# A change to a kernel

A Trainium2 kernel in raw Bass. Each change is traced through the code before it is run; then its result is given, and at the end why.

## The inputs

From the reference program:

~~~python
D_MODEL = 1024
BATCH = 1
SEQ = 1024
DEPTH = 1
SSM_WIDTH = D_MODEL // 2
SSM_GROUP = 16
SSM_GROUPS = SSM_WIDTH // SSM_GROUP
SSM_STATE = 64
SSM_CHUNK_MAX = 512
DT_MIN = 1e-3
DT_MAX = 1e-1
ATTN_HEADS = 8
HEAD_DIM = 64
ATTN_WIDTH = ATTN_HEADS * HEAD_DIM
IDX_HEADS = 8
IDX_DIM = 64
IDX_SCALE = (IDX_HEADS * IDX_DIM) ** -0.5
TOPK_MAX = 256
Q_BLOCK = 128
RMS_EPS = 1e-6
IN_WIDTHS = (
    SSM_WIDTH,
    SSM_WIDTH,
    ATTN_WIDTH,
    HEAD_DIM,
    HEAD_DIM,
    ATTN_WIDTH,
    IDX_HEADS * IDX_DIM,
    IDX_DIM,
    IDX_HEADS,
    D_MODEL,
    D_MODEL,
)
IN_COLS = sum(IN_WIDTHS)
IN_SPLITS = tuple(int(s) for s in np.cumsum(IN_WIDTHS)[:-1])
D_MIX = 2 * D_MODEL
D_ATT = D_MIX // 2
ATT_HEAD_DIM = 64
ATT_HEADS = D_ATT // ATT_HEAD_DIM
ATT_STEPS = 128
DILATIONS = (1, 4, 16)
D_SSM = D_MIX - D_ATT
SSM_HEAD_DIM = 64
SSM_HEADS = D_SSM // SSM_HEAD_DIM
SSM_GROUPS_2 = 2
SSM_STATE_2 = 128
CONV_WIDTH = 4
CHUNK = 128
NORM_EPS = 1e-5
def setup_inputs(seed=0):
    out = dict(first_inputs(seed))
    for name, value in second_inputs(seed + 1).items():
        if name != "x":
            out[name + "_2"] = value
    return out
def setup_inputs(seed=0):
    import zlib
    import numpy as np
    out = dict(_drawn_inputs(seed))
    spreads = {}
    factors = {'norm_g': 8.0,
     'b_mod': 8.0,
     'a_re': 64.0,
     'a_im': 64.0,
     'b_re': 64.0,
     'b_im': 64.0,
     'c_re': 64.0,
     'c_im': 64.0,
     'log_dt': 64.0,
     'b_glu': 50.274,
     'conv_b_2': 3.46,
     'ln_b_2': 2.676}
    for name, (base, spread) in spreads.items():
        noise = np.random.default_rng([zlib.crc32(name.encode()), seed]).standard_normal(out[name].shape)
        drawn = base * np.exp(spread * noise) if base else spread * noise
        out[name] = __import__('jax').numpy.asarray(drawn.astype(out[name].dtype))
    for name, factor in factors.items():
        out[name] = (out[name] * factor).astype(out[name].dtype)
    return out
~~~

## The kernel

This version passes the check below. Parts that the changes do not touch are left out, as marked.

~~~python
from contextlib import ExitStack
import numpy as np
# ... lines 3 to 8 stand in the diff
P = 128
SEQ = 1024
D = 1024
KD = D // P
NT = SEQ // P
LOADW = 4096
BANK = 512
SSM_W = 512
PAIRS = 16
PG = 16
SUB = 4
# ... lines 20 to 22 left out
DH = 64
# ... lines 24 to 61 left out
LOADS = weight_plan()
def unit_plan():
# ... lines 64 to 67 left out
    units, first = [], {}
    for name in LOADS:
        first[name] = len(units)
# ... lines 71 to 76 stand in the diff
def unit_bank(u):
# ... lines 78 to 83 left out
def layer_kernel(nc, x, loads, params, consts, rows, alibi, out, x2_dram):
    ctx = ExitStack()
    with ctx:
        def sb(name, shape):
            return ctx.enter_context(nc.sbuf_tensor(name, shape, F32))
        def sem(name):
            return ctx.enter_context(nc.semaphore(name))
        W = sb("W", [P, 2, LOADW])
        hT = sb("hT", [P, KD, SEQ])
        arena = sb("arena", [P, 31744])
        pk = sb("pk", [P, NPARAM])
        ck = sb("ck", [P, NCONST])
        small = sb("small", [P, 2816])
        ps = ctx.enter_context(nc.psum_tensor("ps", [P, 8, BANK], F32))
        def area(a, n, pattern=None, **k):
            v = arena[:, a:a + n]
            return v.rearrange(pattern, **k) if pattern else v
        def par(name):
            return pk[:, PARAMS[name]]
# ... lines 103 to 108 stand in the diff
            return v.rearrange(pattern, **k) if pattern else v
        ident, tri, ones = con("ident"), con("tri"), con("ones")
        XR0 = area(11776, 8192, "p (t d) -> p t d", t=NT)
        SC = area(0, 4608)
        qiT = area(4608, 4096, "p (f t) -> p f t", f=4)
        yaT = qiT
        qT1 = qiT
# ... lines 116 to 121 stand in the diff
        mT = area(11776, 8192, "p (f t) -> p f t", f=KD)
        zaT = area(19968, 4096, "p (f t) -> p f t", f=4)
        ybT = zaT
        zbT = area(24064, 4096, "p (f t) -> p f t", f=4)
        relu_sl = [area(24064 + 1024 * s, 1024) for s in range(2)]
        tmp = [area(28160 + 512 * s, 512) for s in range(4)]
# ... lines 128 to 140 left out
        Z = area(0, 8192, "p (t d) -> p t d", t=NT)
        xs = area(8192, 8192, "p (t d) -> p t d", t=NT)
        mixS = area(8192, 8192, "p (f t) -> p f t", f=KD)
# ... lines 144 to 158 left out
        YA = area(0, 8192, "p (t d) -> p t d", t=NT)
# ... lines 160 to 166 stand in the diff
        nlog = area(30720, 1024)
        res = area(0, 8192, "p (t d) -> p t d", t=NT)
# ... lines 169 to 171 left out
                   pt=[area(30208 + 512 * s, 512) for s in range(2)])
# ... lines 173 to 178 stand in the diff
        sc1 = little(8)
# ... lines 180 to 195 left out
        s_w = [sem(f"weights_loaded{i}") for i in range(2)]
        s_par = sem("params_loaded")
        s_x = sem("x_loaded")
        s_unit = sem("unit_multiplied")
        s_free = sem("unit_evacuated")
# ... lines 201 to 206 stand in the diff
        s_root = sem("root_ready")
# ... lines 208 to 224 left out
        s_hout = sem("states_ready")
# ... lines 226 to 231 stand in the diff
        s_gate = sem("gate_ready")
# ... lines 233 to 235 left out
        s_ht2 = sem("second_hT_written")
# ... lines 237 to 252 left out
        s_nrm = {n: [sem(f"{n}_{w}") for w in ("squares", "mean", "root", "scaled", "transposed", "placed")]
                 for n in ("ssm", "att")}
        s_alibi = sem("alibi_loaded")
        s_zs = sem("pair_gate_ready")
        s_ln = [sem(f"layernorm_{w}") for w in ("sum", "mean", "squares", "var", "root", "row")]
        s_out = sem("output_stored")
        s_att = [{w: sem(f"att{b}_{w}") for w in ("scores", "biased", "exp", "transposed", "copied", "weighted",
                                                  "read", "yT", "yT_used")} for b in (1, 2)]
        block = ctx.enter_context(nc.Block())
        def unit_end(name):
            n = LOADS.index(name)
            return FIRST[LOADS[n + 1]] if n + 1 < len(LOADS) else len(UNITS)
# ... lines 265 to 293 left out
        def _(pool):
            chain = [0]
            def link(ins):
                chain[0] += 1
                ins.then_inc(s_g, 1)
# ... lines 299 to 307 stand in the diff
                t1, t2 = (area(31368 + 64 * n, 64, "p (g q) -> p g q", g=BATCH_PAIRS) for n in range(2))
                cr = par("cr").rearrange("p (g q) -> p g q", g=PAIRS)[:, gs, :]
                ci = par("ci").rearrange("p (g q) -> p g q", g=PAIRS)[:, gs, :]
                if b:
                    pool.wait_ge(s_yps, b)
                for k in range(5):
# ... lines 314 to 317 left out
                    for half in range(2):
                        rows_, cols = slice(64 * half, 64 * half + 64), slice(PG * half, PG * half + PG)
# ... lines 320 to 324 left out
                    for half in range(2):
                        rows_, cols = slice(64 * half, 64 * half + 64), slice(PG * half, PG * half + PG)
# ... lines 327 to 335 left out
                link(mult(turn, con("step").unsqueeze(1).to_broadcast([P, BATCH_PAIRS, NCH]),
                          frac[:, gs].unsqueeze(2).to_broadcast([P, BATCH_PAIRS, NCH])))
                link(nc.gpsimd.tensor_scalar(sinT, cosT, ROUND, None, ALU.add))
# ... lines 339 to 362 stand in the diff
            pool.wait_ge(s_att[0]["scores"], 64)
            pool.wait_ge(s_att[0]["yT"], NT)
            pool.wait_ge(s_att[0]["yT_used"], NT)
            nc.gpsimd.dma_start(bgate, rows[0]).then_inc(s_row, 16)
# ... lines 367 to 372 stand in the diff
                link(mult(tmp[i % 4], tmp[i % 4], gate[:, cols]))
                nc.gpsimd.tensor_tensor(XR[:, i % 8, cols], XR[:, i % 8, cols], tmp[i % 4], ALU.add).then_inc(s_comb, 1)
# ... lines 375 to 399 stand in the diff
            pool.wait_ge(s_out, 16 * NT)
        @block.tensor
# ... lines 402 to 472 stand in the diff
                    unit(u)
            def turn_tiles(src, made, read, count0=0):
                for n in range(16):
                    k, half = n // 2, n % 2
                    if n >= 4:
                        pe.wait_ge(read, n - 3)
# ... lines 479 to 481 left out
                    last.then_inc(made, 1)
            def attention(sems, items, groups, q_of, k_of, v_of, tiles, extra=None):
# ... lines 484 to 489 left out
                        pe.wait_ge(sems["read"], outer - 1)
# ... lines 491 to 495 left out
                for n in range(len(items) + 1):
# ... lines 497 to 506 left out
                    if n >= 1:
                        pe.wait_ge(sems["exp"], n)
                        for g, b0, nb in groups[n - 1]:
# ... lines 510 to 515 left out
                            last.then_inc(sems["transposed"], 1)
# ... lines 517 to 524 left out
            for n in range(4):
                units(f"mod{n}")
            pe.wait_ge(s_xn, NT)
            turn_tiles(XR0, s_xt, s_ht)
# ... lines 529 to 550 stand in the diff
                pe.wait_ge(s_bhg, 2 * (b + 1))
# ... lines 552 to 573 left out
                for g in range(BATCH_PAIRS):
                    o = ps[:, 4 + g // 2, (g % 2) * NCH:(g % 2 + 1) * NCH]
                    mm(o, TP[:, g, :], U[:, BATCH_PAIRS * b + g, :], start=True, stop=False)
                    for r in range(2):
# ... lines 578 to 584 stand in the diff
            pe.wait_ge(s_comb, 8)
            units("ao")
            units("q")
            units("zb")
            pe.wait_ge(s_free, unit_end("zb"))
            pe.wait_ge(s_ysm, 4)
            def y_turn(n):
                if n >= 10 and (n - 10) % 8 == 0 or n == 65:
                    i = min((n - 10) // 8, 7) if n != 65 else 7
                    pe.wait_ge(s_att[0]["read"], i + 1)
                    if i >= 2:
                        pe.wait_ge(s_att[0]["yT_used"], i - 1)
                    for j in range(4):
# ... lines 598 to 608 stand in the diff
            units("gb0")
            units("gb1")
            units("bo")
            units("gate0")
            units("gate1")
            pe.wait_ge(s_comb, 40)
            units("out0")
            units("out1")
            pe.wait_ge(s_x2, NT)
            turn_tiles(XR, s_xt2, s_ht2)
            pe.wait_ge(s_ht2, 16)
            units("dt")
            def turn_channels(ct):
                pe.wait_ge(s_silu, ct + 1)
                src = cxs[ct % 2] if ct < 8 else BTf[:, ct - 8, :]
# ... lines 624 to 653 left out
            for m in range(16):
# ... lines 655 to 664 left out
                mm(ps[:, 5, :], Btok[:, c, g, :], xgd[:, 0:512], start=True, stop=True).then_inc(s_yd, 1)
            pe.wait_ge(s_yo, 16)
            pe.wait_ge(s_nrm["ssm"][3], NT)
            turn_tiles(Z, s_nrm["ssm"][4], s_nrm["ssm"][5])
            pe.wait_ge(s_nrm["ssm"][5], 16)
            units("pair0")
            def next_pair(n):
                j, step = n // 16 + 1, n % 16
                if j < 8 and step in PAIR_UNIT_STEPS:
# ... lines 674 to 681 stand in the diff
            turn_tiles(YA, s_nrm["att"][4], s_nrm["att"][5])
            pe.wait_ge(s_nrm["att"][5], 16)
# ... lines 684 to 686 left out
        def _(act):
            A = nc.scalar.activation
            chain = [0]
            def link(ins):
                chain[0] += 1
                ins.then_inc(s_a, 1)
                act.wait_ge(s_a, chain[0])
            def evac(u):
                name, i = UNITS[u]
                act.wait_ge(s_unit, u + 1)
                bank = ps[:, unit_bank(u), :]
                half = slice((i % 2) * 512, (i % 2) * 512 + 512)
                if name[:3] == "mod":
# ... lines 700 to 706 stand in the diff
                elif name == "qi":
                    last = A(qiT[:, i // 2, half], bank, ACT.Copy)
                elif name == "xa":
# ... lines 710 to 743 left out
                elif name in ("zs0", "zs1"):
                    last = A(Z[:, i, int(name[2]) * 512:int(name[2]) * 512 + 512], bank, ACT.Silu)
                elif name[:4] == "pair":
# ... lines 747 to 766 stand in the diff
                    evac(u)
            def squares(src, sem_, junk):
                for t in range(NT):
                    last = A(junk(t), src[:, t, :], ACT.Square, accum_out=ss[:, t:t + 1])
# ... lines 771 to 776 stand in the diff
                        keys = P * (items[n][2] + 1)
                        act.wait_ge(sems["biased"], n + 1)
                        t = tiles["sbuf"][n % 2][:, 0:keys]
                        outer, inner = items[n][0], items[n][1]
                        if outer >= 2 and inner == 0:
                            act.wait_ge(sems["read"], outer - 1)
                        A(t, t, ACT.Exp, bias=mneg4[:, n % 4:n % 4 + 1], scale=-1.0,
                          accum_out=den[:, (outer % 2) * 8 + inner:(outer % 2) * 8 + inner + 1]).then_inc(sems["exp"], 1)
# ... lines 785 to 787 left out
            A(csil, par("c"), ACT.Silu).then_inc(s_csil, 1)
# ... lines 789 to 792 left out
            A(dts, par("ldt"), ACT.Exp).then_inc(s_prm, 1)
# ... lines 794 to 796 left out
            evacs("qi")
            act.wait_ge(s_prv, 1)
            A(r1, ard, ACT.Exp)
# ... lines 800 to 806 stand in the diff
                if n >= 2:
                    act.wait_ge(s_ixa, n - 1)
# ... lines 809 to 814 stand in the diff
                A(cosT, cosT, ACT.Sin, scale=-SIN_SCALE, bias=half_pi)
                A(sinT, sinT, ACT.Sin, scale=SIN_SCALE).then_inc(s_trig, 1)
# ... lines 817 to 821 left out
                A(TP.rearrange("p g m -> p (g m)"), ps[:, 6, :], ACT.Copy).then_inc(s_ste, 1)
# ... lines 823 to 825 left out
                for j in range(4):
                    for s in range(SUB):
                        dst = yaT[32 * j:32 * j + 32, b, :].rearrange("p (c s) -> p s c", s=SUB)[:, s, :]
# ... lines 829 to 839 left out
            act.wait_ge(s_att[0]["yT_used"], 8)
# ... lines 841 to 843 left out
            act.wait_ge(s_att[0]["yT"], 8)
            evacs("gate0")
            evacs("gate1")
            act.wait_ge(s_comb, 40)
            evacs("out0")
            evacs("out1")
            act.wait_ge(s_comb, 56)
            squares(XR, s_ssq, lambda t: hT[:, t, :])
            act.wait_ge(s_mean, 2)
# ... lines 853 to 859 stand in the diff
            A(aexp, par("alog"), ACT.Exp)
            A(dtv, dtv, ACT.Ln, bias=1.0).then_inc(s_dta, 1)
            def activate(ct):
# ... lines 863 to 865 left out
                dst = cxs[ct % 2] if ct < 8 else (BTf[:, ct - 8, :] if ct < 10 else CTf[:, ct - 10, :])
                A(dst, acc[ct % 2], ACT.Silu, bias=par("convb")[:, ct:ct + 1]).then_inc(s_silu, 1)
# ... lines 868 to 888 left out
# ... lines 889 to 894 stand in the diff
# ... lines 895 to 897 left out
            attention(s_att[1], items2, groups2, at2, next_pair)
            act.wait_ge(s_att[1]["read"], 16)
# ... lines 900 to 905 stand in the diff
# ... lines 906 to 913 left out
        def _(dve):
            chain = [0]
            V = nc.vector
            def link(ins):
                chain[0] += 1
                ins.then_inc(s_v, 1)
                dve.wait_ge(s_v, chain[0])
            def mult(o, a, b):
                return V.tensor_tensor(o, a, b, ALU.mult)
# ... lines 923 to 1022 left out
            for r in range(2):
# ... lines 1024 to 1029 stand in the diff
                    keys = P * (i + 1)
# ... lines 1031 to 1034 left out
                    else:
                        dve.wait_ge(s_ixa, n)
                        V.scalar_tensor_tensor(sc_at(i), relu_sl[n % 2][:, 0:keys], w, sc_at(i), ALU.mult,
                                               ALU.add).then_inc(s_ixa, 1)
# ... lines 1039 to 1045 left out
            for b in range(4):
# ... lines 1047 to 1050 left out
                for s in range(SUB):
# ... lines 1052 to 1054 left out
                    for r in range(2):
                        mult(t1, bb[:, r, gs], er)
                        link(mult(t2, bb[:, 1 - r, gs], ei))
                        for half in range(2):
                            rows_, cols = slice(64 * half, 64 * half + 64), slice(PG * half, PG * half + PG)
# ... lines 1060 to 1088 left out
                V.tensor_tensor(gr, by_pair(rot_a), by_pair(rot_b), ALU.subtract).then_inc(s_hout, 1)
                dve.wait_ge(s_yps, b + 1)
                for g in range(BATCH_PAIRS):
                    q = BATCH_PAIRS * b + g
# ... lines 1093 to 1098 stand in the diff
                    link(V.match_replace(sc_at(i), mx, sc_at(i), TAKEN))
                V.tensor_scalar(sc_at(i), sc_at(i), TAKEN_LIMIT, BIG, ALU.is_gt, ALU.mult).then_inc(s_mask, 1)
            dve.wait_ge(s_mask, 6)
            dve.wait_ge(s_comb, 24)
            def close1(i, o, r):
                if i >= 2:
                    dve.wait_ge(s_att[0]["yT"], i - 1)
                y = ytile[:, (i % 2) * 512:(i % 2) * 512 + 512]
                mult(y.rearrange("p (a d) -> p a d", a=8), o, r).then_inc(s_att[0]["read"], 1)
                if i >= 1:
# ... lines 1109 to 1116 stand in the diff
            dve.wait_ge(s_row, 32)
            V.tensor_tensor(gate, gate, bgate, ALU.add).then_inc(s_gate, 1)
            norm_scale((s_ssq, 2), s_mean, (s_root, 2), RMS_EPS)
            for t in range(NT):
                V.scalar_tensor_tensor(XR[:, t, :], XR[:, t, :], rs[:, t:t + 1], frow, ALU.mult, ALU.mult)\
# ... lines 1122 to 1128 stand in the diff
            link(V.tensor_tensor(by_chunk(dtr), by_chunk(dtr), par("dtb").unsqueeze(1).to_broadcast([P, NT, 16]),
                                 ALU.add))
# ... lines 1131 to 1136 left out
            def place(ct):
                dve.wait_ge(s_ct, ct + 1)
                src = ps[:, 4 + 2 * (ct % 2):6 + 2 * (ct % 2), :].rearrange("p a (t c) -> p (a t) c", t=4)
                dst = xs[:, :, ct * P:(ct + 1) * P] if ct < 8 else Btok[:, :, ct - 8, :]
# ... lines 1141 to 1163 left out
            for m in range(16):
# ... lines 1165 to 1187 left out
                z_ = Z[:, c, g * 512:g * 512 + 512]
                mult(z_, z_, y)
                H = hst[:, g * 512:g * 512 + 512]
# ... lines 1191 to 1205 stand in the diff
                t = TB[h % 2]
                if it[1] == 0:
                    link(V.scalar_tensor_tensor(t, dist, SLOPES[h], nlog, ALU.mult, ALU.add))
                return t[:, 896 - P * i:1024]
            def close2(h, o, r):
# ... lines 1211 to 1221 stand in the diff
                j = int(name[2])
                dve.wait_ge(s_unit, u + 1)
                v = res[:, 2 * i:2 * i + 2, j * 256:(j + 1) * 256]
                V.scalar_tensor_tensor(v, v, ALPHA, ps[:, unit_bank(u), :].rearrange("p (t c) -> p t c", t=2),
                                       ALU.mult, ALU.add).then_inc(s_free, 1)
# ... lines 1227 to 1229 left out
            V.tensor_scalar(rs, ss, 1.0 / D, NORM_EPS, ALU.mult, ALU.add).then_inc(s_ln[3], 1)
# ... lines 1231 to 1240 left out
    def tiles(w, cols=None):
# ... lines 1242 to 1251 left out
    q2, k2, v2, z2, zs2, xbc2, dt2 = np.split(w_in2, np.cumsum([1024, 1024, 1024, 1024, 1024, 1536]), axis=1)
    made = {
        "small": np.concatenate([at["k"], at["k"], at["ki"], at["ki"], at["v"], at["wi"]], axis=1),
        "qi": at["qi"], "xa": at["xa"], "za": at["za"], "q": at["q"], "zb": at["zb"],
        "glu": a["w_glu"][0], "ao": a["w_a_o"][0], "bo": a["w_b_o"][0], "dt": dt2}
# ... lines 1257 to 1259 left out
        cols = slice(512 * n, 512 * n + 512)
# ... lines 1261 to 1265 left out
        cols = slice(128 * j, 128 * j + 128)
# ... lines 1267 to 1324 left out
~~~

## The check

Each version is built for the chip and then run in the instruction-level simulator with its race detector on. The run must end, and the outputs must be finite and agree with the reference within bounds. A version can fail by a data race, a semaphore race, a deadlock, NaN or inf, wrong values, a read of memory that it has not written, or a refusal by the build. The simulator fills memory that was never written with NaN and refuses most reads of bytes that still belong to an earlier tile. The race detector takes semaphore waits and drains, with what follows from them, as order. Queue order serves between TensorE's matmuls and transposes, except in the row-tile case below; on another engine it does not order a compute instruction's write after an earlier compute instruction's read, whatever the distance. It also counts as data races, when nothing orders them, two engines on one PSUM bank and 32-partition quadrant, reads included; two matmuls from different row tiles of one tiling mode into one bank and quadrant; and two Pool instructions in which different Q7 cores both read or both write the same 16 partitions, the cores being counted from each operand's start partition. A wait on an engine's compute instruction covers its earlier compute instructions. Most reads of SBUF or PSUM bytes last written under another tensor's name are refused, padding included.

## Change 1, to the kernel above

~~~diff
--- before.py
+++ after.py
@@ -3,6 +3,7 @@
 import concourse.bass as bass
 from concourse import mybir
 F32 = mybir.dt.float32
+BF16 = mybir.dt.bfloat16
 ALU = mybir.AluOpType
 ACT = mybir.ActivationFunctionType
 AX_X = mybir.AxisListType.X
@@ -71,6 +72,10 @@
         units += [(name, i) for i in range(count.get(name, 8))]
     return units, first
 UNITS, FIRST = unit_plan()
+WHOLE = {"mod0", "mod1", "mod2", "mod3", "gate0", "gate1", "small", "qi"}
+SPLIT_LOADS = [n for n in LOADS if n not in WHOLE]
+LOW, HIGH = 0, 1
+PRODUCTS = ((LOW, HIGH), (HIGH, LOW), (HIGH, HIGH))
 WIDE_BANKS = 4
 PAIR0 = FIRST["pair0"]
 PAIR_END = FIRST["wo0"]
@@ -103,6 +108,17 @@
         def con(name):
             return ck[:, CONSTS[name]]
         cursor = [0]
+        def parts(v):
+            b = v.bitcast(BF16)
+            names = "abc"[:len(v.shape) - 2]
+            lead = " ".join(names)
+            return b.rearrange(f"p {lead} (n two) -> p {lead} n two", two=2)
+        def low(v):
+            b = parts(v)
+            return b[:, :, LOW] if len(v.shape) == 2 else b[:, :, :, LOW]
+        def high(v):
+            b = parts(v)
+            return b[:, :, HIGH] if len(v.shape) == 2 else b[:, :, :, HIGH]
         def little(n, pattern=None, **k):
             v = small[:, cursor[0]:cursor[0] + n]
             cursor[0] += n
@@ -116,6 +132,7 @@
         gbT = area(0, 8192, "p (f t) -> p f t", f=KD)
         kiT = area(8704, 1024)
         ytile = area(8704, 1024)
+        kiT_odd = area(26112, 1024)
         kT1 = area(9728, 1024)
         vw = area(10752, 1024, "p (t c) -> p t c", t=NT)
         U = area(11776, 4096, "p (g c) -> p g c", g=PAIRS)
@@ -160,7 +177,7 @@
         pq = [area(16384 + 4096 * s, 1024) for s in range(2)]
         pkT = [area(17408 + 4096 * s, 1024) for s in range(2)]
         pv_ = [area(18432 + 4096 * s, 1024, "p (t c) -> p t c", t=NT) for s in range(2)]
-        pz = [area(19456 + 4096 * s, 1024, "p (t c) -> p t c", t=NT) for s in range(2)]
+        pk_odd = [area(19456 + 4096 * s, 1024) for s in range(2)]
         mixA = area(16384, 8192, "p (f t) -> p f t", f=KD)
         TB = [area(24576 + 1024 * s, 1024) for s in range(2)]
         dist = area(29696, 1024)
@@ -173,6 +190,7 @@
         at2 = dict(sbuf=[area(26624 + 1024 * s, 1024) for s in range(2)],
                    pt=[area(28672 + 512 * s, 512) for s in range(2)])
         zt = little(1024)
+        kT1_odd = zt
         ss = little(8)
         rs = little(8)
         csil = little(8)
@@ -201,6 +219,11 @@
         s_v = sem("vector_step")
         s_a = sem("scalar_step")
         s_g = sem("gpsimd_step")
+        s_pack = sem("load_split")
+        s_zero = sem("key_halves_zeroed")
+        s_hsp = sem("hT_split")
+        s_h2 = sem("second_hT_high")
+        s_mixh = {n: sem(f"{n}_mix_high") for n in ("ssm", "att")}
         s_csil = sem("silu_c_ready")
         s_ssq = sem("squares_summed")
         s_mean = sem("mean_square_ready")
@@ -226,6 +249,7 @@
         s_yps = sem("state_outputs_made")
         s_ysm = sem("state_outputs_added")
         s_ya = sem("gelu_placed")
+        s_yas = sem("gelu_split")
         s_comb = sem("unit_combined")
         s_row = sem("rows_loaded")
         s_xr = sem("residual_loaded")
@@ -299,9 +323,21 @@
                 pool.wait_ge(s_g, chain[0])
             def mult(o, a, b):
                 return nc.gpsimd.tensor_tensor(o, a, b, ALU.mult)
+            def split(name):
+                n = LOADS.index(name)
+                pool.wait_ge(s_w[n % 2], 16 * (n // 2 + 1))
+                w = W[:, n % 2, :]
+                nc.gpsimd.tensor_tensor(low(w), w, high(w), ALU.subtract).then_inc(s_pack, 1)
+                pool.wait_ge(s_pack, SPLIT_LOADS.index(name) + 1)
+            nc.gpsimd.memset(kT1[64:128, :], 0.0).then_inc(s_zero, 1)
+            nc.gpsimd.memset(kiT[64:128, :], 0.0).then_inc(s_zero, 1)
+            nc.gpsimd.memset(kT1_odd[0:64, :], 0.0).then_inc(s_zero, 1)
+            nc.gpsimd.memset(kiT_odd[0:64, :], 0.0).then_inc(s_zero, 1)
             pool.wait_ge(s_prv, 3)
             pool.wait_ge(s_ht, 16)
             link(nc.gpsimd.memset(CE[:], 0.0))
+            split("xa")
+            split("za")
             pool.wait_ge(s_ixa, 6 * HEADS1)
             for b in range(4):
                 gs = slice(BATCH_PAIRS * b, BATCH_PAIRS * (b + 1))
@@ -339,24 +375,37 @@
                 link(nc.gpsimd.tensor_scalar(sinT, sinT, ROUND, None, ALU.subtract))
                 nc.gpsimd.tensor_tensor(sinT, cosT, sinT, ALU.subtract).then_inc(s_turn, 1)
                 pool.wait_ge(s_turn, b + 1)
+                if b == 0:
+                    split("glu")
+            split("ga0")
             for c in range(8):
                 ct, half = c // 2, c % 2
                 za = zaT[:, ct, half * 512:half * 512 + 512]
                 a, s = tmp[(2 * c) % 4], tmp[(2 * c + 1) % 4]
                 pool.wait_ge(s_free, FIRST["glu"] + 2 * c + 2)
                 link(mult(a, a, za))
-                mult(za, a, s).then_inc(s_comb, 1)
+                link(mult(za, a, s))
+                nc.gpsimd.tensor_tensor(low(za), za, high(za), ALU.subtract).then_inc(s_comb, 1)
                 pool.wait_ge(s_comb, c + 1)
+            split("ga1")
+            split("ao")
+            split("q")
             for i in range(16):
                 pool.wait_ge(s_free, FIRST["ao"] + i + 1)
                 m = mT[:, i // 2, (i % 2) * 512:(i % 2) * 512 + 512]
                 mult(m, m, tmp[i % 4]).then_inc(s_comb, 1)
                 pool.wait_ge(s_comb, 9 + i)
+            split("zb")
+            split("gb0")
+            split("gb1")
+            split("bo")
             for i in range(16):
                 pool.wait_ge(s_free, FIRST["bo"] + i + 1)
                 cols = slice((i % 2) * 512, (i % 2) * 512 + 512)
                 link(mult(tmp[i % 4], tmp[i % 4], gbT[:, i // 2, cols]))
-                nc.gpsimd.tensor_tensor(mT[:, i // 2, cols], mT[:, i // 2, cols], tmp[i % 4], ALU.add).then_inc(s_comb, 1)
+                m = mT[:, i // 2, cols]
+                link(nc.gpsimd.tensor_tensor(m, m, tmp[i % 4], ALU.add))
+                nc.gpsimd.tensor_tensor(low(m), m, high(m), ALU.subtract).then_inc(s_comb, 1)
                 pool.wait_ge(s_comb, 25 + i)
             pool.wait_ge(s_comb, 40)
             nc.gpsimd.dma_start(XR[:], x.rearrange("(t p) d -> p t d", p=P)).then_inc(s_xr, 16)
@@ -367,6 +416,8 @@
             nc.gpsimd.dma_start(frow, rows[1]).then_inc(s_row, 16)
             pool.wait_ge(s_gate, 1)
             pool.wait_ge(s_xr, 16)
+            split("out0")
+            split("out1")
             for i in range(16):
                 pool.wait_ge(s_free, FIRST["out0"] + i + 1)
                 cols = slice((i // 8) * 512, (i // 8) * 512 + 512)
@@ -375,25 +426,37 @@
                 pool.wait_ge(s_comb, 41 + i)
             nc.gpsimd.dma_start(dist, alibi[0]).then_inc(s_alibi, 16)
             nc.gpsimd.dma_start(nlog, alibi[1]).then_inc(s_alibi, 16)
+            split("dt")
+            split("xbc0")
             for t in range(NT):
                 pool.wait_ge(s_x2, t + 1)
                 nc.gpsimd.dma_start(x2_dram[t], XR[:, t, :]).then_inc(s_x2st, 16)
+            for name in ("xbc1", "xbc2", "zs0", "zs1", "pair0", "pair1"):
+                split(name)
             for m in range(16):
                 pool.wait_ge(s_dec, m + 1)
                 pool.wait_ge(s_dif, m + 1)
                 mult(dec, dec, cbm.unsqueeze(1).to_broadcast([P, 8, CHUNK])).then_inc(s_mt, 1)
                 pool.wait_ge(s_mt, m + 1)
+            pool.wait_ge(s_nrm["ssm"][5], 16)
+            for s in range(2):
+                nc.gpsimd.memset(pkT[s][64:128, :], 0.0).then_inc(s_zero, 1)
+                nc.gpsimd.memset(pk_odd[s][0:64, :], 0.0).then_inc(s_zero, 1)
             for j in range(8):
                 pool.wait_ge(s_free, FIRST[f"pair{j}"] + 8)
-                z_ = pz[j % 2].rearrange("p t c -> p (t c)")
-                link(mult(zt, zt, z_))
-                nc.gpsimd.tensor_tensor(z_, z_, zt, ALU.add).then_inc(s_zs, 1)
+                z_ = YA[:, :, j * P:(j + 1) * P]
+                t_ = zt.rearrange("p (t c) -> p t c", t=NT)
+                link(mult(t_, t_, z_))
+                nc.gpsimd.tensor_tensor(z_, z_, t_, ALU.add).then_inc(s_zs, 1)
                 pool.wait_ge(s_zs, j + 1)
+                split(f"pair{j + 2}" if j < 6 else f"wo{j - 6}")
             pool.wait_ge(s_nrm["att"][4], 16)
             pool.wait_ge(s_x2st, 16 * NT)
             nc.gpsimd.dma_start(res[:], x2_dram.rearrange("t p d -> p t d")).then_inc(s_xr, 16)
             nc.gpsimd.dma_start(lng, rows[2]).then_inc(s_row, 16)
             nc.gpsimd.dma_start(lnb, rows[3]).then_inc(s_row, 16)
+            split("wo2")
+            split("wo3")
             for t in range(NT):
                 pool.wait_ge(s_ln[5], t + 1)
                 nc.gpsimd.dma_start(out[t * P:(t + 1) * P, :], res[:, t, :]).then_inc(s_out, 16)
@@ -402,71 +465,77 @@
         def _(pe):
             mm = nc.tensor.matmul
             def operands(name, i):
+                whole = name in WHOLE
                 w = W[:, LOADS.index(name) % 2, :]
-                w8 = w.rearrange("p (k n) -> p k n", k=KD)
-                w4 = w.rearrange("p (k n) -> p k n", k=4)
+                def weights(steps, k, c0, n):
+                    v = w.rearrange("p (k n) -> p k n", k=steps)[:, k, c0:c0 + n]
+                    return v if whole else parts(v)
+                def acts(tile, k, t0, n):
+                    v = tile[:, k, t0:t0 + n]
+                    return v if whole else parts(v)
                 half = (i % 2) * 512
+                full = slice(0, 512)
                 if name[:3] == "mod":
-                    return KD, [(slice(ct, ct + 1), lambda k, ct=ct: w8[:, k, ct * P:(ct + 1) * P],
+                    return KD, [(slice(ct, ct + 1), lambda k, ct=ct: weights(KD, k, ct * P, P),
                                  lambda k: csil[:, k:k + 1]) for ct in range(4)]
                 if name[:4] == "gate":
-                    return KD, [(slice(0, 512), lambda k: csil[:, k:k + 1].to_broadcast([P, P]), lambda k: w8[:, k, :])]
-                if name == "small" and i < 4:
-                    return KD, [(slice(0, 512), lambda k: w8[:, k, (i // 2) * P:(i // 2) * P + P],
-                                 lambda k: hT[:, k, half:half + 512])]
-                if name == "small":
-                    return KD, [(slice(j * P, j * P + 72),
-                                 lambda k, t=4 * (i - 4) + j: hT[:, k, t * P:(t + 1) * P],
-                                 lambda k: w8[:, k, 256:328]) for j in range(4)]
+                    return KD, [(full, lambda k: csil[:, k:k + 1].to_broadcast([P, P]),
+                                 lambda k: weights(KD, k, 0, 512))]
+                if name == "small" and i >= 4:
+                    return KD, [(slice(j * P, j * P + 72), lambda k, t=4 * (i - 4) + j: acts(hT, k, t * P, P),
+                                 lambda k: weights(KD, k, 256, 72)) for j in range(4)]
                 if name == "xa":
-                    perm = [hT[:, k, :].rearrange("p (c s) -> p s c", s=SUB)[:, 2 * (i % 2):2 * (i % 2) + 2, :]
-                            for k in range(KD)]
-                    return KD, [(slice(0, 512), lambda k: w8[:, k, (i // 2) * P:(i // 2) * P + P], lambda k: perm[k])]
-                if name in ("qi", "q", "zb", "za", "ga0", "ga1", "gb0", "gb1", "xbc0", "xbc1", "xbc2"):
-                    return KD, [(slice(0, 512), lambda k: w8[:, k, (i // 2) * P:(i // 2) * P + P],
-                                 lambda k: hT[:, k, half:half + 512])]
+                    def by_place(k):
+                        v = parts(hT[:, k, :]).rearrange("p (c s) two -> p s c two", s=SUB)
+                        return v[:, 2 * (i % 2):2 * (i % 2) + 2]
+                    return KD, [(full, lambda k: weights(KD, k, (i // 2) * P, P), by_place)]
                 if name == "glu":
                     c0 = (i % 2) * 512 + (i // 4) * P
                     h0 = ((i // 2) % 2) * 512
-                    return 4, [(slice(0, 512), lambda k: w4[:, k, c0:c0 + P], lambda k: yaT[:, k, h0:h0 + 512])]
+                    return 4, [(full, lambda k: weights(4, k, c0, P), lambda k: acts(yaT, k, h0, 512))]
                 if name in ("ao", "bo"):
                     src = zaT if name == "ao" else ybT
-                    return 4, [(slice(0, 512), lambda k: w4[:, k, (i // 2) * P:(i // 2) * P + P],
-                                lambda k: src[:, k, half:half + 512])]
-                if name in ("out0", "out1"):
-                    return KD, [(slice(0, 512), lambda k: mT[:, k, i * P:(i + 1) * P], lambda k: w8[:, k, :])]
-                if name in ("zs0", "zs1"):
-                    return KD, [(slice(0, 512), lambda k: hT[:, k, i * P:(i + 1) * P], lambda k: w8[:, k, :])]
+                    return 4, [(full, lambda k: weights(4, k, (i // 2) * P, P), lambda k: acts(src, k, half, 512))]
+                if name in ("out0", "out1", "zs0", "zs1"):
+                    src = mT if name[0] == "o" else hT
+                    return KD, [(full, lambda k: acts(src, k, i * P, P), lambda k: weights(KD, k, 0, 512))]
                 if name == "dt":
-                    return KD, [(slice(t * 16, t * 16 + 16), lambda k, t=t: hT[:, k, t * P:(t + 1) * P],
-                                 lambda k: w8[:, k, 0:16]) for t in range(NT)]
-                if name[:4] == "pair" and i < 4:
-                    return KD, [(slice(0, 512), lambda k: w8[:, k, (i // 2) * P:(i // 2) * P + P],
-                                 lambda k: hT[:, k, half:half + 512])]
-                if name[:4] == "pair":
-                    c0 = (i // 2) * P
-                    return KD, [(slice(j * P, j * P + P), lambda k, t=4 * (i % 2) + j: hT[:, k, t * P:(t + 1) * P],
-                                 lambda k: w8[:, k, c0:c0 + P]) for j in range(4)]
-                w16 = w.rearrange("p (k n) -> p k n", k=16)
-                return 16, [(slice(j * 256, j * 256 + 256),
-                             lambda k, t=2 * i + j: (mixA if k < 8 else mixS)[:, k % 8, t * P:(t + 1) * P],
-                             lambda k: w16[:, k, :]) for j in range(2)]
+                    return KD, [(slice(t * 16, t * 16 + 16), lambda k, t=t: acts(hT, k, t * P, P),
+                                 lambda k: weights(KD, k, 0, 16)) for t in range(NT)]
+                if name[:4] == "pair" and i >= 4:
+                    return KD, [(slice(j * 256, j * 256 + 256), lambda k, t=2 * (i - 4) + j: acts(hT, k, t * P, P),
+                                 lambda k: weights(KD, k, 256, 256)) for j in range(2)]
+                if name[:2] == "wo":
+                    return 16, [(slice(j * 256, j * 256 + 256),
+                                 lambda k, t=2 * i + j: acts(mixA if k < 8 else mixS, k % 8, t * P, P),
+                                 lambda k: weights(16, k, 0, 256)) for j in range(2)]
+                return KD, [(full, lambda k: weights(KD, k, (i // 2) * P, P), lambda k: acts(hT, k, half, 512))]
             def unit(u):
                 name, i = UNITS[u]
                 n = LOADS.index(name)
+                whole = name in WHOLE
                 if i == 0:
-                    pe.wait_ge(s_w[n % 2], 16 * (n // 2 + 1))
+                    if whole:
+                        pe.wait_ge(s_w[n % 2], 16 * (n // 2 + 1))
+                    else:
+                        pe.wait_ge(s_pack, SPLIT_LOADS.index(name) + 1)
                 before = bank_before(u)
                 if before is not None:
                     pe.wait_ge(s_free, before + 1)
                 steps, pieces = operands(name, i)
                 for cols, lhs, rhs in pieces:
                     for k in range(steps):
+                        left, right = lhs(k), rhs(k)
                         o = ps[:, unit_bank(u), cols]
-                        r = rhs(k)
-                        if len(r.shape) == 3:
-                            o = o.rearrange("p (a b) -> p a b", a=r.shape[1])
-                        last = mm(o, lhs(k), r, start=(k == 0), stop=(k == steps - 1))
+                        if whole:
+                            last = mm(o, left, right, start=(k == 0), stop=(k == steps - 1))
+                            continue
+                        if len(right.shape) == 4:
+                            o = o.rearrange("p (a b) -> p a b", a=right.shape[1])
+                        for a, b in PRODUCTS:
+                            r = right[:, :, b] if len(right.shape) == 3 else right[:, :, :, b]
+                            last = mm(o, left[:, :, a], r, start=(k == 0 and (a, b) == PRODUCTS[0]),
+                                      stop=(k == steps - 1 and (a, b) == PRODUCTS[-1]))
                 last.then_inc(s_unit, 1)
             def units(name):
                 for u in range(FIRST[name], unit_end(name)):
@@ -529,22 +598,22 @@
             pe.wait_ge(s_ht, 16)
             units("small")
             units("qi")
-            units("xa")
             pe.wait_ge(s_free, unit_end("qi"))
             n = 0
             for i in range(2, NT):
                 for h in range(HEADS1):
                     if n >= 2:
                         pe.wait_ge(s_ixr, n - 1)
-                    rows_ = slice(64 * (h % 2), 64 * (h % 2) + 64)
                     keys = P * (i + 1)
                     for a in range(0, keys, BANK):
                         e = min(a + BANK, keys)
-                        last = mm(ps[:, 4 + 2 * (n % 2) + a // BANK, 0:e - a], qiT[rows_, h // 2, i * P:(i + 1) * P],
-                                  kiT[rows_, a:e], start=True, stop=True)
+                        last = mm(ps[:, 4 + 2 * (n % 2) + a // BANK, 0:e - a], qiT[:, h // 2, i * P:(i + 1) * P],
+                                  (kiT_odd if h % 2 else kiT)[:, a:e], start=True, stop=True)
                     last.then_inc(s_ixs, 1)
                     n += 1
             pe.wait_ge(s_ixr, n)
+            pe.wait_ge(s_hsp, 1)
+            units("xa")
             pe.wait_ge(s_free, unit_end("xa"))
             for b in range(4):
                 pe.wait_ge(s_bh, b + 1)
@@ -578,7 +647,7 @@
                         last = mm(o, CE[:, r, g, 4:8, :].rearrange("p s q -> p (s q)"), Gs[r][:, g, 0:NCH],
                                   start=False, stop=(r == 1))
                 last.then_inc(s_yps, 1)
-            pe.wait_ge(s_ya, 4)
+            pe.wait_ge(s_yas, 4)
             units("glu")
             units("ga0")
             units("ga1")
@@ -598,11 +667,9 @@
                         last = nc.tensor.transpose(ps[:, i % 2, j * P:(j + 1) * P],
                                                    ytile[:, (i % 2) * 512 + j * P:(i % 2) * 512 + (j + 1) * P], ident)
                     last.then_inc(s_att[0]["yT"], 1)
-            def rows_of(h):
-                return slice(64 * (h % 2), 64 * (h % 2) + 64)
             attention(s_att[0], items1, groups1,
-                      lambda it: qT1[rows_of(it[3]), it[3] // 2, it[2] * P:(it[2] + 1) * P],
-                      lambda it: kT1[rows_of(it[3]), :],
+                      lambda it: qT1[:, it[3] // 2, it[2] * P:(it[2] + 1) * P],
+                      lambda it: kT1_odd if it[3] % 2 else kT1,
                       lambda it, b: vw[:, b, 0:DH], at1, y_turn)
             y_turn(65)
             pe.wait_ge(s_att[0]["yT_used"], 8)
@@ -674,8 +741,8 @@
                     unit(FIRST[f"pair{j}"] + PAIR_UNIT_STEPS.index(step))
             pe.wait_ge(s_free, unit_end("pair0"))
             attention(s_att[1], items2, groups2,
-                      lambda it: pq[(it[3] // 2) % 2][rows_of(it[3]), it[2] * P:(it[2] + 1) * P],
-                      lambda it: pkT[(it[3] // 2) % 2][rows_of(it[3]), :],
+                      lambda it: pq[(it[3] // 2) % 2][:, it[2] * P:(it[2] + 1) * P],
+                      lambda it: (pk_odd if it[3] % 2 else pkT)[(it[3] // 2) % 2],
                       lambda it, b: pv_[(it[3] // 2) % 2][:, b, DH * (it[3] % 2):DH * (it[3] % 2) + DH],
                       at2, next_pair)
             pe.wait_ge(s_nrm["att"][3], NT)
@@ -700,7 +767,11 @@
                     n = int(name[3])
                     last = A(modv[:, 4 * n:4 * n + 4], bank[:, 0:4], ACT.Copy)
                 elif name == "small" and i < 4:
-                    last = A((kT1 if i < 2 else kiT)[:, half], bank, ACT.Copy)
+                    even, odd = (kT1, kT1_odd) if i < 2 else (kiT, kiT_odd)
+                    if i == 0:
+                        act.wait_ge(s_zero, 4)
+                    A(even[0:64, half], bank[0:64], ACT.Copy)
+                    last = A(odd[64:128, half], bank[64:128], ACT.Copy)
                 elif name == "small":
                     last = A(vw[:, 4 * (i - 4):4 * (i - 3), 0:72],
                              bank.rearrange("p (t c) -> p t c", t=4)[:, :, 0:72], ACT.Copy)
@@ -747,20 +818,21 @@
                     j = int(name[4])
                     if i == 0 and j >= 2:
                         act.wait_ge(s_att[1]["read"], 2 * (j - 1))
-                    if i == 6 and j >= 1:
+                    if i == 4 and j >= 1:
                         act.wait_ge(s_zs, j)
+                    if i == 0 and j == 0:
+                        act.wait_ge(s_zero, 8)
                     if i < 2:
                         last = A(pq[j % 2][:, half], bank, ACT.Copy, scale=-ATTN_SCALE)
                     elif i < 4:
-                        last = A(pkT[j % 2][:, half], bank, ACT.Copy)
+                        A(pkT[j % 2][0:64, half], bank[0:64], ACT.Copy)
+                        last = A(pk_odd[j % 2][64:128, half], bank[64:128], ACT.Copy)
                     else:
-                        b4 = bank.rearrange("p (t c) -> p t c", t=4)
-                        ts_ = slice(4 * (i % 2), 4 * (i % 2) + 4)
-                        if i < 6:
-                            last = A(pv_[j % 2][:, ts_, :], b4, ACT.Copy)
-                        else:
-                            A(zt[:, half], bank, ACT.Tanh, scale=0.5)
-                            last = A(pz[j % 2][:, ts_, :], b4, ACT.Copy, scale=0.5)
+                        b2 = bank.rearrange("p (t c) -> p t c", t=2)
+                        ts_ = slice(2 * (i - 4), 2 * (i - 4) + 2)
+                        A(pv_[j % 2][:, ts_, :], b2[:, :, 0:P], ACT.Copy)
+                        A(zt.rearrange("p (t c) -> p t c", t=NT)[:, ts_, :], b2[:, :, P:2 * P], ACT.Tanh, scale=0.5)
+                        last = A(YA[:, ts_, j * P:(j + 1) * P], b2[:, :, P:2 * P], ACT.Copy, scale=0.5)
                 last.then_inc(s_free, 1)
             def evacs(name):
                 for u in range(FIRST[name], unit_end(name)):
@@ -771,6 +843,11 @@
                     if t < NT - 1 and junk(t) is junk(t + 1):
                         link(last)
                 last.then_inc(sem_, 1)
+            def high_tiles(dst, gains, made, done):
+                for n in range(16):
+                    act.wait_ge(made, n + 1)
+                    A(high(dst[:, n // 2, (n % 2) * 512:(n % 2) * 512 + 512]), ps[:, 4 + n % 4, :], ACT.Copy,
+                      scale=gains[:, n // 2:n // 2 + 1]).then_inc(done, 1)
             def attention(sems, items, groups, tiles, extra=None):
                 for n in range(len(items) + 1):
                     if n < len(items):
@@ -800,7 +877,6 @@
             A(rho, ard, ACT.Exp, scale=4.0).then_inc(s_prm, 1)
             A(th, th, ACT.Sin)
             A(r2, r2, ACT.Sin, scale=-1.0, bias=half_pi).then_inc(s_prm, 1)
-            evacs("xa")
             for n in range(6 * HEADS1):
                 keys = P * (2 + n // HEADS1 + 1)
                 act.wait_ge(s_ixs, n + 1)
@@ -809,6 +885,7 @@
                 b = 4 + 2 * (n % 2)
                 A(relu_sl[n % 2][:, 0:keys], ps[:, b:b + 2, :].rearrange("p a b -> p (a b)")[:, 0:keys], ACT.Relu,
                   scale=IDX_SCALE).then_inc(s_ixr, 1)
+            evacs("xa")
             for b in range(4):
                 act.wait_ge(s_turn, b + 1)
                 link(A(cosT, sinT, ACT.Abs))
@@ -853,7 +930,8 @@
             A(rs, rs, ACT.Sqrt).then_inc(s_root, 1)
             for n in range(16):
                 act.wait_ge(s_xt2, n + 1)
-                A(hT[:, n // 2, (n % 2) * 512:(n % 2) * 512 + 512], ps[:, 4 + n % 4, :], ACT.Copy).then_inc(s_ht2, 1)
+                A(high(hT[:, n // 2, (n % 2) * 512:(n % 2) * 512 + 512]), ps[:, 4 + n % 4, :], ACT.Copy)\
+                    .then_inc(s_h2, 1)
             evacs("dt")
             act.wait_ge(s_dtv, 1)
             link(A(dtv, dtv, ACT.Exp, scale=-1.0))
@@ -889,6 +967,7 @@
             squares(Z, s_nrm["ssm"][0], lambda t: dif_flat)
             act.wait_ge(s_nrm["ssm"][1], 1)
             A(rs, rs, ACT.Sqrt).then_inc(s_nrm["ssm"][2], 1)
+            high_tiles(mixS, par("ssmg"), s_nrm["ssm"][4], s_mixh["ssm"])
             act.wait_ge(s_nrm["ssm"][5], 16)
             evacs("pair0")
             def next_pair(n):
@@ -900,6 +979,7 @@
             squares(YA, s_nrm["att"][0], lambda t: mixA[:, t, :])
             act.wait_ge(s_nrm["att"][1], 1)
             A(rs, rs, ACT.Sqrt).then_inc(s_nrm["att"][2], 1)
+            high_tiles(mixA, par("attg"), s_nrm["att"][4], s_mixh["att"])
             act.wait_ge(s_free, len(UNITS))
             for t in range(NT):
                 last = A(hT[:, t, :], res[:, t, :], ACT.Copy, accum_out=ss[:, t:t + 1])
@@ -1024,6 +1104,10 @@
                 last = V.memset(Gs[r][:], 0.0)
             last.then_inc(s_prv, 1)
             dve.wait_ge(s_prv, 3)
+            dve.wait_ge(s_unit, unit_end("qi"))
+            for k in range(KD):
+                last = V.tensor_tensor(low(hT[:, k, :]), hT[:, k, :], high(hT[:, k, :]), ALU.subtract)
+            last.then_inc(s_hsp, 1)
             n = 0
             for i in range(2, NT):
                 for h in range(HEADS1):
@@ -1093,6 +1177,8 @@
                     last = V.scalar_tensor_tensor(U[:, q, :], U[:, q, :], par("dskip")[:, q:q + 1],
                                                   ps[:, 4 + g // 2, (g % 2) * NCH:(g % 2 + 1) * NCH], ALU.mult, ALU.add)
                 last.then_inc(s_ysm, 1)
+                dve.wait_ge(s_ya, b + 1)
+                V.tensor_tensor(low(yaT[:, b, :]), yaT[:, b, :], high(yaT[:, b, :]), ALU.subtract).then_inc(s_yas, 1)
             for i in range(2, NT):
                 for _ in range(TOPK // 8):
                     link(V.max(mx, sc_at(i)))
@@ -1109,8 +1195,9 @@
                     gate_rows(i - 1)
             def gate_rows(i):
                 dve.wait_ge(s_att[0]["yT"], i + 1)
-                mult(ybT[:, :, i * P:(i + 1) * P], ps[:, i % 2, :].rearrange("p (f t) -> p f t", f=4),
-                     zbT[:, :, i * P:(i + 1) * P]).then_inc(s_att[0]["yT_used"], 1)
+                v = ybT[:, :, i * P:(i + 1) * P]
+                link(mult(v, ps[:, i % 2, :].rearrange("p (f t) -> p f t", f=4), zbT[:, :, i * P:(i + 1) * P]))
+                V.tensor_tensor(low(v), v, high(v), ALU.subtract).then_inc(s_att[0]["yT_used"], 1)
             attention(s_att[0], items1, groups1, at1, lambda it: sc_at(it[2]), close1)
             gate_rows(7)
             dve.wait_ge(s_free, unit_end("gate1"))
@@ -1122,7 +1209,10 @@
                     .then_inc(s_x2, 1)
             def by_chunk(v):
                 return v.rearrange("p (c h) -> p c h", h=16)
-            dve.wait_ge(s_ht2, 16)
+            for n in range(16):
+                dve.wait_ge(s_h2, n + 1)
+                v = hT[:, n // 2, (n % 2) * 512:(n % 2) * 512 + 512]
+                V.tensor_tensor(low(v), ps[:, 4 + n % 4, :], high(v), ALU.subtract).then_inc(s_ht2, 1)
             for s in range(2):
                 link(V.memset(raw[s][:, 0:3], 0.0))
             dve.wait_ge(s_free, unit_end("dt"))
@@ -1191,15 +1281,16 @@
                 link(mult(heads(H), heads(H), per_head(ctot)))
                 V.tensor_tensor(H, H, ps[:, 5, :], ALU.add).then_inc(s_yo, 1)
             dve.wait_ge(s_yo, 16)
-            def norm_rows(src, dst, gains, sems):
+            def norm_rows(src, dst, gains, sems, high_done):
                 norm_scale((sems[0], 1), sems[1], (sems[2], 1), NORM_EPS)
                 for t in range(NT):
                     V.tensor_scalar(src[:, t, :], src[:, t, :], rs[:, t:t + 1], None, ALU.mult).then_inc(sems[3], 1)
                 for n in range(16):
-                    dve.wait_ge(sems[4], n + 1)
-                    V.tensor_scalar(dst[:, n // 2, (n % 2) * 512:(n % 2) * 512 + 512], ps[:, 4 + n % 4, :],
-                                    gains[:, n // 2:n // 2 + 1], None, ALU.mult).then_inc(sems[5], 1)
-            norm_rows(Z, mixS, par("ssmg"), s_nrm["ssm"])
+                    dve.wait_ge(high_done, n + 1)
+                    v = dst[:, n // 2, (n % 2) * 512:(n % 2) * 512 + 512]
+                    V.scalar_tensor_tensor(low(v), ps[:, 4 + n % 4, :], gains[:, n // 2:n // 2 + 1], high(v),
+                                           ALU.mult, ALU.subtract).then_inc(sems[5], 1)
+            norm_rows(Z, mixS, par("ssmg"), s_nrm["ssm"], s_mixh["ssm"])
             dve.wait_ge(s_alibi, 32)
             def bias2(it):
                 h, i = it[3], it[2]
@@ -1211,11 +1302,10 @@
                 j = h // 2
                 dve.wait_ge(s_zs, j + 1)
                 y = YA[:, :, h * DH:(h + 1) * DH]
-                link(mult(y, o, r))
-                mult(y, y, pz[j % 2][:, :, DH * (h % 2):DH * (h % 2) + DH])\
-                    .then_inc(s_att[1]["read"], 1)
+                link(mult(y, o, y))
+                mult(y, y, r).then_inc(s_att[1]["read"], 1)
             attention(s_att[1], items2, groups2, at2, bias2, close2)
-            norm_rows(YA, mixA, par("attg"), s_nrm["att"])
+            norm_rows(YA, mixA, par("attg"), s_nrm["att"], s_mixh["att"])
             dve.wait_ge(s_xr, 32)
             for u in range(FIRST["wo0"], len(UNITS)):
                 name, i = UNITS[u]
~~~

### Trace

1. The hunks in order.
- BF16, WHOLE, SPLIT_LOADS and PRODUCTS, then `parts`/`low`/`high` views of fp32 words.
- `kiT_odd` at 26112, `kT1_odd` on `zt`, `pk_odd` on the old `pz`.
- Semaphores s_pack, s_zero, s_hsp, s_h2, s_mixh, s_yas.
- Pool: four memsets, `split` of each load in SPLIT_LOADS, low halves of za and mT, four more memsets, pair gate moved into YA.
- PE: bf16 triple products, xa moved after the index scores, full-height keys.
- ACT: split key evacuations, new pair evacuation, `high_tiles`, high half of the second hT.
- DVE: low halves of hT, yaT, ybT, second hT and the norms; close2 reordered.

2. Views. For a 2-D `v` [P,n], `parts` gives [P,n,2]; index 0 is the lower half of the word. `high(v)` read in place is the truncated value, and v − high(v) is exact before rounding to bf16. Does writing `low(w)` while reading `w` spoil it? Each element reads its own word and writes only that word's lower half; no other element reads it. The upper half stays. For [P,4,128] the view is [P,4,128,2] and `b[:, :, :, LOW]` fits.

3. Precision. Dropping low·low loses about 2^-16 relative. The top-k selection is the sensitive part; `small` and `qi` are in WHOLE, so they stay fp32. hT must be whole until then: `dve.wait_ge(s_unit, unit_end("qi"))` precedes the DVE split. PE then takes `pe.wait_ge(s_hsp, 1)` before xa, and DVE's last increment covers its earlier splits. gate0/1 use csil, not hT.

4. Products. xa: `by_place` gives [P,2,256,2]; `right[:, :, :, b]` is [P,2,256] and `o` is rearranged with a=2. start is set only for k=0 with (LOW,HIGH), stop only at the last k with (HIGH,HIGH): 24 matmuls in a group of KD. A later piece's start clears the bank's bits (the Trainium skill, PSUM page), but the earlier piece is finished and keeps its data. Operands are bf16 on both sides, fp32 out.

5. Counts of s_pack. Pool order: xa, za, glu, ga0, ga1, ao, q, zb, gb0, gb1, bo, out0, out1, dt, xbc0-2, zs0, zs1, pair0-7, wo0-3. The order of LOADS is left out; the PE's printed unit order agrees. `split` waits for its own index+1, and PE waits for the same value.

6. Can pool block on a load whose buffer is not free? The loader is left out; a two-slot buffer needs load n−2 used up. za needs qi: early. glu (b=0) needs xa, which PE runs after the index scores, needing nothing later from pool. ga0 follows all four batches. ga1 needs glu, q needs ga1, all before the ao loop, and ga precedes ao on PE. zb needs ao, whose loop is done. bo needs gb0, after attention 1, which needs only s_comb 24 from pool. out0/out1 need gate0/gate1. xbc1 needs dt; pair1 needs zs1, before the m loop since on DVE that loop reads Z. In the pair loop, j=0 splits pair2 after pair0 is evacuated; j=5 splits pair7; j=6,7 split wo0, wo1. wo2 needs wo0 multiplied; wo3 needs wo1, whose banks need wo0 evacuated, and that needs s_xr 32: the res DMA is issued before both splits. No cycle.

7. Key halves, stage 1. kT1 9728, kiT 8704, kiT_odd 26112..27136; relu_sl ends at 26112 and tmp starts at 28160. zbT covers kiT_odd but is evacuated after the index scores. Lines 128 to 140 are left out, so other names there are not seen. ACT waits `s_zero` 4 before unit small 0, and PE waits s_free afterwards, so zeros reach PE by chain. Even heads use rows 0-63 with zeros below, odd heads the reverse; q rows are finite. zt is not written again until pair0.

8. Key halves, stage 2. Memsets wait `s_nrm["ssm"][5]` 16; ACT waits s_zero 8 at pair0, i=0. pkT[0] 17408, pk_odd[0] 19456, pk_odd[1] ends at 24576 where TB begins. Evacuations write only rows 0-63 and 64-127, so the zeros last for all eight pairs. Do different Q7 cores meet? Memsets from partition 64 put other cores on those partitions than pool's writes from partition 0, but waits order them: ACT takes s_zero before its key evacuations, and pool's next writes from partition 0 wait for s_prv 3 in stage 1 and for s_free of pair0 in stage 2.

9. Index scores and xa. `pe.wait_ge(s_ht, 16)` still protects banks 4-7, `pe.wait_ge(s_free, unit_end("qi"))` covers ACT's evacuations into qiT, kiT and kiT_odd, and xa waits s_ixr n first. ACT moved `evacs("xa")` after its relu loop, in agreement with PE; DVE's index loop does not use U.

10. yaT. DVE batch b increments s_ysm and then waits s_ya b+1. The old `pe.wait_ge(s_ya, 4)` shows four increments; the printed ACT writes are to `yaT[..., b, :]` in batch b, so no later batch of DVE work is awaited by the visible part. Lines 823 to 825 are left out. PE waits s_yas 4, which follows all of them.

11. za, mT, ybT. `link(mult(za, a, s))` precedes low(za); mT has a link before its low; gate_rows links the product first. Increments sit on the low write, so ao, out and bo see both halves. ao is finished before ybT overwrites zaT (`dve.wait_ge(s_comb, 24)`).

12. Second hT and norms. For n=0 ACT reads bank 4, then DVE by s_h2 1; n=4 reuses bank 4 only after `read` reaches 1, an increment of DVE. n=15 uses bank 7. ACT and DVE never hold one bank together, as ACT's next tile is in another bank and its return to this one needs PE's retransposition. mixA was squares' junk on ACT: is the rewrite a same-engine hazard? `act.wait_ge(s_nrm["att"][1], 1)` goes through DVE's wait on the squares, closing it. Low = ps·gain − high has one PSUM tensor input.

13. Pair gate. Unit i=4..7 covers t=2(i−4)+j, 0..7, columns 256..511 as v then z. z/2 goes to YA columns j·128, tanh to zt after s_zs j. Z is dead, its transposes being done at ssm[5] 16. Pool links t·z, then adds. close2 waits s_zs j+1, links y=o·y, then y·r: same value as before. Columns of different pairs are disjoint, so ACT writing pair j+1 does not touch DVE's pair j.

14. Weighing. No fault is found. The riskiest new access is kiT_odd at 26112, against names in lines left out; among printed ones, the handover of one PSUM bank from ACT to DVE in the norms, closed by `dve.wait_ge(high_done, n + 1)`. The forecast is a pass, with doubt left for the unseen aliases.

Verdict before the run: it passes the check (chance of passing: 75 in 100).

### Result

The version passed the check.

## Why change 1 passed

A near version produced NaN or inf:

~~~text
NonfiniteError: arena has 242 nan elements, 0.3692626953125%
~~~

From that version to this one:

~~~diff
--- before.py
+++ after.py
@@ -250,4 +250,5 @@
         s_ysm = sem("state_outputs_added")
         s_ya = sem("gelu_placed")
+        s_yas = sem("gelu_split")
         s_comb = sem("unit_combined")
         s_row = sem("rows_loaded")
@@ -384,5 +385,6 @@
                 pool.wait_ge(s_free, FIRST["glu"] + 2 * c + 2)
                 link(mult(a, a, za))
-                mult(za, a, s).then_inc(s_comb, 1)
+                link(mult(za, a, s))
+                nc.gpsimd.tensor_tensor(low(za), za, high(za), ALU.subtract).then_inc(s_comb, 1)
                 pool.wait_ge(s_comb, c + 1)
             split("ga1")
@@ -402,5 +404,7 @@
                 cols = slice((i % 2) * 512, (i % 2) * 512 + 512)
                 link(mult(tmp[i % 4], tmp[i % 4], gbT[:, i // 2, cols]))
-                nc.gpsimd.tensor_tensor(mT[:, i // 2, cols], mT[:, i // 2, cols], tmp[i % 4], ALU.add).then_inc(s_comb, 1)
+                m = mT[:, i // 2, cols]
+                link(nc.gpsimd.tensor_tensor(m, m, tmp[i % 4], ALU.add))
+                nc.gpsimd.tensor_tensor(low(m), m, high(m), ALU.subtract).then_inc(s_comb, 1)
                 pool.wait_ge(s_comb, 25 + i)
             pool.wait_ge(s_comb, 40)
@@ -644,5 +648,5 @@
                                   start=False, stop=(r == 1))
                 last.then_inc(s_yps, 1)
-            pe.wait_ge(s_ya, 4)
+            pe.wait_ge(s_yas, 4)
             units("glu")
             units("ga0")
@@ -1174,4 +1178,6 @@
                                                   ps[:, 4 + g // 2, (g % 2) * NCH:(g % 2 + 1) * NCH], ALU.mult, ALU.add)
                 last.then_inc(s_ysm, 1)
+                dve.wait_ge(s_ya, b + 1)
+                V.tensor_tensor(low(yaT[:, b, :]), yaT[:, b, :], high(yaT[:, b, :]), ALU.subtract).then_inc(s_yas, 1)
             for i in range(2, NT):
                 for _ in range(TOPK // 8):
@@ -1190,6 +1196,7 @@
             def gate_rows(i):
                 dve.wait_ge(s_att[0]["yT"], i + 1)
-                mult(ybT[:, :, i * P:(i + 1) * P], ps[:, i % 2, :].rearrange("p (f t) -> p f t", f=4),
-                     zbT[:, :, i * P:(i + 1) * P]).then_inc(s_att[0]["yT_used"], 1)
+                v = ybT[:, :, i * P:(i + 1) * P]
+                link(mult(v, ps[:, i % 2, :].rearrange("p (f t) -> p f t", f=4), zbT[:, :, i * P:(i + 1) * P]))
+                V.tensor_tensor(low(v), v, high(v), ALU.subtract).then_inc(s_att[0]["yT_used"], 1)
             attention(s_att[0], items1, groups1, at1, lambda it: sc_at(it[2]), close1)
             gate_rows(7)
~~~

The easiest break is an activation whose fp32 word is read as two bf16 values without anyone writing the lower one. For `glu`, `acts(yaT, k, h0, 512)` returns `parts(v)`, so the matmuls read index LOW. The line that keeps this right is `V.tensor_tensor(low(yaT[:, b, :]), ...).then_inc(s_yas, 1)`, with `pe.wait_ge(s_yas, 4)` before `units("glu")`. In `zaT`, `mT` and `ybT` the subtraction carries the increment that the consumer's wait follows.

The near version lacks all four subtractions, while its PE already multiplies by the low halves. The lower 16 bits of an fp32 mantissa, read as bf16, have an exponent of all ones in about 1 pattern in 256. The message fits: 242 is 0.3692626953125% of 65,536, one [128, 512] operand, against about 0.39% expected. It names only `arena`. The likely reader is the second `glu` matmul, the first with product (HIGH, LOW) and so the first to read a low half of `yaT`, since `glu` comes first in PE order among units that read these four tiles.

The rule comes from the code and the message: every half-word that `parts` exposes needs its own value. Had the bits been finite, the products would still have been wrong. What a chip does is not run.

The trace in hindsight. The forecast was right. Steps 10 and 11 decided it: they found a low write before the signal for `yaT`, `zaT`, `mT` and `ybT`.
Step 3 is false in "loses about 2^-16 relative": in-place `high` truncates, so each low half reaches nearly 2^-7 of its word and their product nearly 2^-14. Step 13 is false in "same value as before": (o·y)·r replaces (o·r)·z, so rounding can differ.
Steps 5, 6, 7 and 10 rested partly on left-out lines (the order of LOADS, the loader, other arena names, the ACT lines around `yaT`). The pass settles for the simulator the doubts over aliases of `kiT_odd`, the load cycle and the bank handover.

To carry over. When fp32 words are reinterpreted as bf16 pairs for split matmuls, list every tile that reaches the split operand path and find, for each, the write of its low half and the wait that covers that write. An unwritten low half holds leftover mantissa bits, and those can read as NaN.
